# A change to a kernel

A Trainium2 kernel in raw Bass. Each change is traced through the code before it is run; then its result is given, and at the end why.

## The inputs

From the reference program:

~~~python
D_MODEL = 1024
BATCH = 1
SEQ = 2048
DEPTH = 1
DEC_BATCH = 8
DEC_SEQ = 4
PAST_LEN = 16384
PAGE_SIZE = 128
W_A = D_MODEL // 2
HGRN_EXPAND = 128
H_A = W_A // HGRN_EXPAND
DK = HGRN_EXPAND
DV = W_A // H_A
CHUNK = 32
W_B = D_MODEL // 2
POOL_WINDOWS = (2, 4, 8, 16)
N_POOL_GROUPS = len(POOL_WINDOWS)
G_B = W_B // N_POOL_GROUPS
POOL_BUF = max(POOL_WINDOWS) - 1
D_IN = 4 * W_A + 2 * W_B + 2 * D_MODEL
EPS = 1e-6
kernel_name = 'hgrn2_pool_gated_hybrid_step'
_drawn_inputs = setup_inputs
def setup_inputs(seed: int = 0) -> dict:
    key = jax.random.key(seed)
    ks = jax.random.split(key, 14)
    nrm = lambda k, s: jax.random.normal(k, s, jnp.float32)
    return {
        'x_prompt': nrm(ks[0], (BATCH, SEQ, D_MODEL)),
        'x_sample': nrm(ks[1], (DEC_BATCH, DEC_SEQ, D_MODEL)),
        'state_hgrn': 0.5 * nrm(ks[2], (DEPTH, DEC_BATCH, H_A, DK, DV)),
        'state_pool': nrm(ks[3], (DEPTH, DEC_BATCH, POOL_BUF, W_B)),
        'norm_g': 1.0 + 0.02 * nrm(ks[4], (DEPTH, D_MODEL)),
        'w_in': nrm(ks[5], (DEPTH, D_MODEL, D_IN)) * D_MODEL ** -0.5,
        'lb_logits': 0.1 * nrm(ks[6], (DEPTH + 1, W_A)),
        'hgrn_norm_g': 1.0 + 0.02 * nrm(ks[7], (DEPTH, DV)),
        'w_proj_a': nrm(ks[8], (DEPTH, W_A, D_MODEL)) * W_A ** -0.5,
        'w_pool': nrm(ks[9], (DEPTH, N_POOL_GROUPS, G_B, G_B)) * G_B ** -0.5,
        'pool_scale': 1.0 + 0.1 * nrm(ks[10], (DEPTH, W_B)),
        'w_proj_b': nrm(ks[11], (DEPTH, W_B, D_MODEL)) * W_B ** -0.5,
        'w_out': nrm(ks[12], (DEPTH, D_MODEL, D_MODEL)) * D_MODEL ** -0.5,
        'final_norm_g': 1.0 + 0.02 * nrm(ks[13], (D_MODEL,)),
    }
def setup_inputs(seed=0):
    import zlib
    import numpy as np
    out = dict(_drawn_inputs(seed))
    spreads = {}
    factors = {}
    for name, (base, spread) in spreads.items():
        noise = np.random.default_rng([zlib.crc32(name.encode()), seed]).standard_normal(out[name].shape)
        drawn = base * np.exp(spread * noise) if base else spread * noise
        out[name] = __import__('jax').numpy.asarray(drawn.astype(out[name].dtype))
    for name, factor in factors.items():
        out[name] = (out[name] * factor).astype(out[name].dtype)
    return out
~~~

## The kernel

This version passes the check below. Parts that the changes do not touch are left out, as marked.

~~~python
from contextlib import ExitStack
import numpy as np
import concourse.bass as bass
from concourse import mybir
F32 = mybir.dt.float32
F32R = mybir.dt.float32r
U32 = mybir.dt.uint32
ALU = mybir.AluOpType
ACT = mybir.ActivationFunctionType
P = 128
D = 1024
KD = D // P
SEQ = 2048
NB, NT = 8, 4
SAMPLE = NB * NT
T = 416
TILES = (SEQ + SAMPLE) // T
H = 4
G = 4
CHUNK = 32
NG = 3
PT = T - SAMPLE
BUF = 15
WINDOWS = (2, 4, 8, 16)
EPS = 1e-6
QSCALE = float(P) ** -0.5
RAW = 2
RING = 4
AHEAD = RING - 1
EARLY = 4
FIRST = EARLY + 2
UNITS = [(kind, h) for h in range(H) for kind in "fqig"]
# ... lines 33 to 38 left out
NU = len(UNITS)
SLOT = {u: s for s, u in enumerate(UNITS)}
ACCS = []
for _kind, _i in UNITS:
    ACCS += [("ya", _i), ("yb", _i)] if _kind == "y" else [(_kind, _i)]
NA = len(ACCS)
ACC = {a: n for n, a in enumerate(ACCS)}
NZ = 4
LAST_ACC = [ACC[("yb", i)] if kind == "y" else ACC[(kind, i)] for kind, i in UNITS]
MIX_SLOT = {22: 0, 23: 1, 25: 2, 26: 3}
MEANS_SPLIT = {19 + 2 * g: g for g in range(G)}
XSQ_SLOT = {28 + 2 * k: k for k in range(KD)}
XNORM = 46
H_SLOT = {47 + k: k for k in range(KD)}
SCALED = [(kind, i) for kind, i in UNITS if kind in ("f", "q", "g", "b", "ma", "mb")]
# ... lines 54 to 63 left out
        B4_USES.append(("xssq", 0))
B5_USES.append(("yssq", 0))
C_NG, C_GN, C_PS, C_FG, C_LB = 0, 8, 9, 13, 21
C_N = 29
Y_ORDER = [k for _, k in sorted([(4 * h + 13, h) for h in range(H)]
                                + [(s + 0.5, 4 + g) for s, g in MIX_SLOT.items()])]
MASKS = 26
ZEROED = 9
LN_EXP = "natural_log_exp_and_others"
LB_STEPS = 8
KJ = 4
DQ, DG, DR0, DR1, DK, C_FAC = 0, 4, 5, 8, 10, 14
POOL_OUT = 3
RC_FIRST = G + 1
YNORM = 4
def step_kernel(nc, xT, w_all, consts, w_pool, s_in, buf_in, yT, sp_out, pp_out, ss_out, ps_out):
    with ExitStack() as ctx:
        start = (int(nc.sbuf_base) + 63) // 64 * 64
        top = [start]
        def put(name, shape, dt=F32, at=None, parts=P):
            size = 4 * int(np.prod(shape))
            if at is None:
                at = top[0]
                top[0] += (size + 31) // 32 * 32
            return nc.alloc_sbuf_tensor_at(name, [parts, *shape], dt, offset=at)
        def region(size):
            at = top[0]
            top[0] += (size + 31) // 32 * 32
            return at
        B = 4 * T
        BS = (B + 255) // 256 * 256
        def begin_at(offset):
            top[0] += (offset - top[0]) % 256
# ... lines 97 to 104 left out
        def pad(name, shape):
            assert 4 * int(np.prod(shape)) <= BS - B
            return put(name, shape, F32, pads.pop())
# ... lines 108 to 144 left out
        ysq = [put(f"ysq{i}", [T], F32, r3 + i * B) for i in range(2)]
        yacc = put("yacc", [T], F32, r3 + 6 * B)
        yrs = put("yrs", [T], F32, r3 + 8 * B)
# ... lines 148 to 152 left out
        sqh = put("sqh", [T], F32R, sqh_at)
        sql = {n: put(f"sql_{n}", [T], F32R, at) for n, at in (("head", hg[names.index("osq")]), ("x", xacc_at),
                                                               ("y", r3 + 6 * B))}
        xrs = xsq[0]
        xr_at = region(KD * B)
        xres = put("xres", [KD, T], F32, xr_at)
# ... lines 159 to 181 left out
        EXT = BUF + T
# ... lines 183 to 190 left out
        cst = pad("cst", [C_N])
# ... lines 192 to 197 left out
        ones_r = put("ones_r", [P], F32R)
        ident = put("ident", [P])
        lb = pad("lb", [8, H])
        eps_t = pad("eps_t", [1])
# ... lines 202 to 205 left out
        Z = [ctx.enter_context(nc.psum_tensor(f"Z{i}", [P, 512], F32)) for i in range(NZ)]
        B4, B5, B6, B7 = [ctx.enter_context(nc.psum_tensor(f"B{i}", [P, 512], F32)) for i in range(4, 8)]
        def sem(name):
            return ctx.enter_context(nc.semaphore(name))
# ... lines 210 to 216 left out
        acc_done, tv_done, tk_done, sc_done = sem("acc_done"), sem("tv_done"), sem("tk_done"), sem("sc_done")
        p_done, o_done, ssq_done, mix_done = sem("p_done"), sem("o_done"), sem("ssq_done"), sem("mix_done")
        xssq_done, yssq_done = sem("xssq_done"), sem("yssq_done")
        whi_made, sq_made, sg_made, sb_made = sem("whi_made"), sem("sq_made"), sem("sg_made"), sem("sb_made")
        logf_made, exp_made, osq_made, rst_made = sem("logf_made"), sem("exp_made"), sem("osq_made"), sem("rst_made")
        xsq_made, xrs_made, hhi_made = sem("xsq_made"), sem("xrs_made"), sem("hhi_made")
        yhi_made, mhi_made, ysq_made, yrs_made = sem("yhi_made"), sem("mhi_made"), sem("ysq_made"), sem("yrs_made")
        lbe_made = sem("lbe_made")
        wlo_made, kin_made, b_made, d_made = sem("wlo_made"), sem("kin_made"), sem("b_made"), sem("d_made")
        q_made, s_made, s0_copied, og_made = sem("q_made"), sem("s_made"), sem("s0_copied"), sem("og_made")
        t1_made, ylo_made, rc_used, pooled_made = sem("t1_made"), sem("ylo_made"), sem("rc_used"), sem("pooled_made")
        hist_kept, ybm_made, mlo_made = sem("hist_kept"), sem("ybm_made"), sem("mlo_made")
        h32_made, hlo_made, y_made, vms_made = sem("h32_made"), sem("hlo_made"), sem("y_made"), sem("vms_made")
        lb_made, zeroed, ptmp_made = sem("lb_made"), sem("zeroed"), sem("ptmp_made")
        wph_made, wplo_made, pmh_made, pml_made = sem("wph_made"), sem("wplo_made"), sem("pmh_made"), sem("pml_made")
        x0_summed, gained, scaled = sem("x0_summed"), sem("gained"), sem("scaled")
        kj_made, dq_made, ktm_made, vtm_made = sem("kj_made"), sem("dq_made"), sem("ktm_made"), sem("vtm_made")
        ssplit, xsplit, ysplit = sem("ssplit"), sem("xsplit"), sem("ysplit")
        ssplit_hi, xsplit_hi, ysplit_hi = sem("ssplit_hi"), sem("xsplit_hi"), sem("ysplit_hi")
        k_made, win_made, merged = sem("k_made"), sem("win_made"), sem("merged")
        xacc_made, yacc_made, masks = sem("xacc_made"), sem("yacc_made"), sem("masks")
        y_made_pool = sem("y_made_pool")
        z_read = [sem(f"z_read{i}") for i in range(NZ)]
        b4_read, b5_read = sem("b4_read"), sem("b5_read")
        def first(t):
            return isinstance(t, int) and t == 0
        def rows(g, j):
            r = 3 - j if g == 1 else j
            return slice(r * CHUNK, (r + 1) * CHUNK)
        def nth(t, per, i):
            return t * per + (i + 1)
        def acc_ready(t, kind, i):
            return nth(t, NA, ACC[(kind, i)])
        def z_bank(kind, i):
            return Z[ACC[(kind, i)] % NZ]
        def z_sem(kind, i):
            return z_read[ACC[(kind, i)] % NZ]
        def z_done(t, kind, i):
            return nth(t, NA // NZ, ACC[(kind, i)] // NZ)
        def b4_done(t, use, h):
            return nth(t, len(B4_USES), B4_USES.index((use, h))) + 1
        def b5_done(t, use, h):
            return nth(t, len(B5_USES), B5_USES.index((use, h)))
        def raw(t, n):
            return wraw0[n - RAW] if first(t) and RAW <= n < EARLY else wraw[n % RAW]
        def raw_landed(engine, t, n):
            if first(t) and n < RAW:
                engine.wait_ge(w_landed[n], 16)
            elif first(t) and n < EARLY:
                engine.wait_ge(w0_landed[n - RAW], 16)
            else:
                engine.wait_ge(w_landed[n % RAW], 16 * (t * (NU // RAW) + n // RAW))
        def s_value(t, last, h, i):
            return t * 4 * H + h * (NG + NB if last else 4) + i + 1
        def p_value(t, last, h, i):
            return t * H + h * (3 if last else 1) + i + 1
        def win_value(t, last, g, level, sample=False):
            before = sum(range(1, g + 1)) * (2 if last else 1)
            return t * 10 + before + (2 * level + sample if last else level) + 1
        def pooled_value(t, last, g):
            return t * G + g + 1
        block = ctx.enter_context(nc.Block())
        @block.sync
        def _(sp):
            for i in range(4):
                sp.dma_start(xin[:, 2 * i:2 * i + 2, :], xT[0, :, 2 * i:2 * i + 2, :]).then_inc(x0_landed[i], 16)
                if i == 0:
                    sp.dma_start(cst[:], consts).then_inc(cst_landed, 16)
                if i < RAW:
                    sp.dma_start(wraw[i][:], w_all[i]).then_inc(w_landed[i], 16)
# ... lines 287 to 292 left out
            def tile(t, last):
                for s in range(NU):
# ... lines 295 to 317 left out
                            sp.dma_start(s0[h][:], s_in[h + 2]).then_inc(s0_landed[h], 16)
                    if s == 32:
                        if last:
                            sp.wait_ge(snew_stored, 16 * H)
                        else:
                            sp.wait_ge(y_stored, t * 16)
                        sp.dma_start(xres[:], xT[t]).then_inc(xres_landed, 16)
                if last:
                    sp.dma_start(sp_out, carry[:]).then_inc(ends_stored, 16)
                    sp.wait_ge(ybm_made, nth(t, G, G - 1))
                    sp.dma_start(pp_out, ext[:, :, PT:PT + BUF]).then_inc(ends_stored, 16)
                    sp.dma_start(ps_out, exts[:, :, :, NT:NT + BUF]).then_inc(ends_stored, 16)
                    parts = [(POOL_OUT, POOL_OUT + 2), (0, 2), (POOL_OUT + 2, KD - 1), (KD - 1, KD), (2, POOL_OUT)]
                    for lo, hi in parts:
                        if hi <= POOL_OUT:
                            sp.wait_ge(y_made_pool, hi)
                        else:
                            sp.wait_ge(y_made, t * KD + hi - POOL_OUT)
                        sp.dma_start(yT[t, :, lo:hi, :], xres[:, lo:hi, :]).then_inc(y_stored, 16)
                    sp.wait_ge(ends_stored, 48)
                    sp.wait_ge(snew_stored, 16 * H)
                    sp.wait_ge(y_stored, 16 * (TILES - 1 + len(parts)))
            def y_store(t):
                sp.wait_ge(y_made, nth(t, KD, KD - 1))
                sp.dma_start(yT[t], xres[:]).then_inc(y_stored, 16)
            tile(0, False)
            with sp.Fori(1, TILES - 1) as t:
                tile(t, False)
            tile(TILES - 1, True)
        @block.tensor
        def _(pe):
            def three(out, parts, k_rhs, first, final):
                (wh, wl), (xh, xl) = parts, k_rhs
                pe.matmul(out, wh, xh, start=first, stop=False)
                pe.matmul(out, wh, xl, start=False, stop=False)
                return pe.matmul(out, wl, xh, start=False, stop=final)
            def small(t, last, s):
                for h in range(H):
                    base = 4 * h
                    if s == base + 12:
                        pe.wait_ge(ssplit, nth(t, H, h))
                        pe.wait_ge(b4_read, b4_done(t, "ssq", h) - 1)
                        sum_squares(B4, "head").then_inc(ssq_done, 1)
                    if s == base + 6:
                        pe.wait_ge(z_sem("i", h), z_done(t, "i", h))
                        if not h:
                            pe.wait_ge(ybm_made, t * G)
                        elif last:
                            pe.wait_ge(s_made, s_value(t, last, h - 1, NG + NB - 1))
# ... lines 367 to 369 left out
                    if s == base + 7:
                        pe.wait_ge(kj_made, nth(t, KJ * H, KJ * h + KJ - 1))
                        if not h:
                            pe.wait_ge(ybm_made, t * G)
                        elif last:
                            pe.wait_ge(s_made, s_value(t, last, h - 1, NG + 3))
# ... lines 376 to 391 left out
                        pe.matmul(B4[0:SAMPLE, PT:T], e2[:, PT:T], e1[:, PT:T], start=True,
                                  stop=True).then_inc(sc_done, 1)
                    if s == base + 8:
                        pe.wait_ge(ktm_made, nth(t, H, h))
# ... lines 396 to 398 left out
                        if not last:
                            mm = pe.matmul(B6[:, 3 * P:4 * P], ktm[:, 3, :], vtm[:, 3, :], start=True, stop=True)
                        mm.then_inc(p_done, 1)
                        if last:
                            pe.wait_ge(vms_made, 2 * h + 1)
# ... lines 404 to 410 left out
                if s in MIX_SLOT:
# ... lines 412 to 418 left out
                    else:
                        pe.wait_ge(ybm_made, nth(t, G, g - 2))
                    three((B6, B7)[g % 2][:, 0:T], (wph[:, g, :], wplo[:, g, :]),
                          (pooled_hi[g % 2][:], pooled_lo[g % 2][:]), True, True).then_inc(mix_done, 1)
                if s == XNORM and not last:
                    pe.wait_ge(b4_read, b4_done(t, "xssq", 0) - 1)
                    pe.wait_ge(xsplit, t + 1)
                    sum_squares(B4, "x").then_inc(xssq_done, 1)
                if s == YNORM and not first(t):
                    y_squares(t - 1, False)
            def transposes(bank, src, done, rest):
                for g in range(NG):
                    pe.transpose(bank[:, g * P:(g + 1) * P], src[:, g * P:(g + 1) * P], ident[:])
                pe.transpose(bank[0:SAMPLE, 3 * P:4 * P], rest[:, PT:T], ident[:]).then_inc(done, 1)
            def sample_products(bank, v):
                pe.matmul(bank[:], ktm[:, 3, :], v[:], start=True, stop=True).then_inc(p_done, 1)
            def y_squares(t, last):
                pe.wait_ge(ysplit, t + 1)
                pe.wait_ge(b5_read, b5_done(t, "yssq", 0) - 1)
                mm = sum_squares(B5, "y", not last)
                if last:
                    pe.wait_ge(ysq_made, nth(t, KD, KD - 1))
                    mm = pe.matmul(B5[:, 0:T], ones_r[:].bitcast(F32), ysq[(KD - 1) % 2][:], start=False, stop=True)
                mm.then_inc(yssq_done, 1)
            def sum_squares(bank, what, final=True):
                pe.matmul(bank[:, 0:T], ones_r[:], sqh[:], start=True, stop=False)
                return pe.matmul(bank[:, 0:T], ones_r[:], sql[what][:], start=False, stop=final)
            def outputs(t, last, h):
                pe.wait_ge(b4_read, b4_done(t, "scores", h))
                pe.wait_ge(b5_read, b5_done(t, "o", h) - 1)
                for g in range(3):
                    c = slice(g * P, (g + 1) * P)
                    pe.matmul(B5[:, c], vtm[:, g, :], at_sb[:, c], start=(g == 0), stop=False,
                              skip_group_check=True)
                a3 = ats[:] if last else at_sb[:, PT:T]
                pe.matmul(B5[:, PT:T], vtm[:, 3, :], a3, start=False, stop=False,
# ... lines 455 to 465 left out
                if last:
                    pe.wait_ge(s0_landed[h % 2], 16 * (h // 2 + 1))
                    for b in range(NB):
                        c = PT + b * NT
                        mm = pe.matmul(B5[:, c:c + NT], s0[h % 2][:, b, :], q2[h % 2][:, c:c + NT],
                                       start=False, stop=(b == NB - 1), skip_group_check=True)
                mm.then_inc(o_done, 1)
            def product(t, s, acc, blocks):
                opened(t, acc)
                out = Z[ACC[acc] % NZ][:, 0:T]
                for i, (k, hi, lo, ready, value) in enumerate(blocks):
                    if ready is not None:
                        pe.wait_ge(ready, value)
                    mm = part(s, out, k, hi, lo, i == 0, i == len(blocks) - 1)
                mm.then_inc(acc_done, 1)
            def opened(t, acc):
                n = ACC[acc]
                pe.wait_ge(z_read[n % NZ], t * (NA // NZ) + n // NZ)
            def part(s, out, k, hi, lo, first, final):
                c = slice(k * P, (k + 1) * P)
                return three(out, (whi[s % RING][:, c], wlo[s % RING][:, c]), (hi[:], lo[:]), first, final)
# ... lines 487 to 496 left out
                        def ready(k):
                            return (ylo_made, nth(t, 8, Y_ORDER.index(k))) if i == 0 else (None, None)
# ... lines 499 to 521 left out
            def first_unit():
                out = Z[0][:, 0:T]
                pe.wait_ge(whi_made, 1)
                for k in range(KD):
                    c = slice(k * P, (k + 1) * P)
                    pe.wait_ge(hhi_made, k + 1)
                    pe.matmul(out, whi[0][:, c], hhi[k][:], start=(k == 0), stop=False)
                    pe.wait_ge(hlo_made, k + 1)
                    pe.matmul(out, whi[0][:, c], hlo[k][:], start=False, stop=False)
                    if k:
                        first_low(out, k - 1, False)
                first_low(out, KD - 1, True).then_inc(acc_done, 1)
            def first_low(out, k, final):
                if k == 0:
                    pe.wait_ge(wlo_made, 1)
                return pe.matmul(out, wlo[0][:, k * P:(k + 1) * P], hhi[k][:], start=False, stop=final)
            def x_squares():
                for i in range(2):
                    pe.wait_ge(x0_summed, KD - 3 + i)
                    mm = pe.matmul(B4[:, 0:T], ones_r[:].bitcast(F32), h0[i][:], start=(i == 0), stop=(i == 1))
                mm.then_inc(xssq_done, 1)
# ... lines 543 to 549 left out
        def _(act):
            def split(t, n):
                raw_landed(act, t, n)
                act.activation(whi[n % RING][:], raw(t, n)[:], ACT.Copy).then_inc(whi_made, 1)
            def x_square(t, k):
                if k == 0:
                    act.wait_ge(xin_landed, 16 * t + 16)
                if k >= 3:
                    act.wait_ge(xacc_made, nth(t, KD - 1, k - 3))
                act.activation(xacc[:] if k == 0 else xsq[k % 2][:], xin[:, k, :],
                               ACT.Square).then_inc(xsq_made, 1)
            def x_norm(value, out):
                act.wait_ge(xssq_done, value)
                act.activation(out[:], B4[:, 0:T], ACT.Ln, bias=eps_t[:], scale=1.0 / D).then_inc(b4_read, 1)
            def x_norm_exp(value, b4_value, out):
                act.wait_ge(b4_read, b4_value)
                act.activation(out[:], out[:], ACT.Exp, scale=-0.5).then_inc(xrs_made, 1)
            def h_hi(value, k):
                act.wait_ge(h32_made, (value - 2) * KD + k + 1)
                act.activation(hhi[k][:], h32[k % 2][:], ACT.Copy).then_inc(hhi_made, 1)
            def sigmoid(t, kind, i, out, done):
                if first(t):
                    act.wait_ge(scaled, SCALED.index((kind, i)) + 1)
                else:
                    act.wait_ge(acc_done, acc_ready(t, kind, i))
                act.activation(out[:], z_bank(kind, i)[:, 0:T], ACT.Sigmoid).then_inc(done, 1)
            def decays(t, last, h):
                act.wait_ge(z_sem("f", h), z_done(t, "f", h))
                act.activation(logf[:], sf[h % 2][:], ACT.Ln, bias=lb0[:, h:h + 1],
                               scale=oml[:, h:h + 1]).then_inc(logf_made, 1)
                act.wait_ge(b_made, nth(t, H, h))
                act.activation(e3[h % 2][:], bc[:], ACT.Exp).then_inc(exp_made, 1)
                act.wait_ge(d_made, nth(t, 2 * H, 2 * h))
                act.activation(e1[:], dd[:], ACT.Exp).then_inc(exp_made, 1)
                act.activation(e2[:], dd[:], ACT.Exp, scale=-1.0).then_inc(exp_made, 1)
                act.wait_ge(d_made, nth(t, 2 * H, 2 * h + 1))
                act.activation(e4[:], dl[:], ACT.Exp).then_inc(exp_made, 1)
            def head_norm(t, h):
                act.wait_ge(ssq_done, nth(t, H, h))
                act.activation(rst[:], B4[:, 0:T], ACT.Ln, bias=eps_t[:], scale=1.0 / P).then_inc(b4_read, 1)
                act.wait_ge(b4_read, b4_done(t, "ssq", h))
                act.activation(rst[:], rst[:], ACT.Exp, scale=-0.5).then_inc(rst_made, 1)
            def tile(t, last):
                for s in range(NU):
# ... lines 594 to 598 left out
                    for h in range(H):
# ... lines 600 to 617 left out
                        if s == 4 * h + 9:
                            act.wait_ge(o_done, nth(t, H, h))
                            act.activation(osq[:], B5[:, 0:T], ACT.Square).then_inc(osq_made, 1)
                            act.activation(o_sb[:], B5[:, 0:T], ACT.Copy).then_inc(b5_read, 1)
                        if s == 4 * h + 13:
                            act.wait_ge(og_made, nth(t, H, h))
# ... lines 624 to 632 left out
                    for g in range(G):
                        if s == 17 + 2 * g and not first(t):
                            act.wait_ge(acc_done, acc_ready(t, "u", g))
                            act.wait_ge(hist_kept, t * G)
                            z = z_bank("u", g)
# ... lines 638 to 661 left out
                    if s in MIX_SLOT:
                        g = MIX_SLOT[s]
                        act.wait_ge(ybm_made, nth(t, G, g))
                        act.activation(yhi[4 + g][:], bg[g % 3][:], ACT.Copy).then_inc(yhi_made, 1)
                    kind, j = UNITS[s - 1] if s else (None, 0)
# ... lines 667 to 672 left out
                    if s == XNORM and not last:
                        act.preload_act_table_set(LN_EXP)
                        x_norm(t + 2, xrs)
                        x_norm_exp(t + 2, b4_done(t, "xssq", 0), xrs)
                    if kind == "y":
                        act.wait_ge(merged, nth(t, KD, j))
                        act.activation(mhi[j][:], mA[j % 2][:], ACT.Copy).then_inc(mhi_made, 1)
                    if s in H_SLOT and not last:
                        h_hi(t + 2, H_SLOT[s])
                    if kind == "out":
                        y_square(t, j)
                if last:
                    y_square(t, KD - 1)
                    act.preload_act_table_set(LN_EXP)
                    y_norm(t)
            def y_norm(t):
                act.wait_ge(yssq_done, t + 1)
                act.activation(yrs[:], B5[:, 0:T], ACT.Ln, bias=eps_t[:], scale=1.0 / D).then_inc(b5_read, 1)
                act.wait_ge(b5_read, b5_done(t, "yssq", 0))
                act.activation(yrs[:], yrs[:], ACT.Exp, scale=-0.5).then_inc(yrs_made, 1)
            def y_square(t, j):
                act.wait_ge(z_sem("out", j), z_done(t, "out", j))
                if j >= 3:
                    act.wait_ge(yacc_made, nth(t, KD - 1, j - 3))
                act.activation(yacc[:] if j == 0 else ysq[j % 2][:], xres[:, j, :], ACT.Square).then_inc(ysq_made, 1)
            act.preload_act_table_set(LN_EXP)
            act.wait_ge(zeroed, ZEROED)
            act.wait_ge(cst_landed, 16)
            def weighted_hi(k):
                act.wait_ge(x0_landed[k // 2], 16)
                act.activation(hhi[k][:], xin[:, k, :], ACT.Copy,
                               scale=cst[:, C_NG + k:C_NG + k + 1]).then_inc(hhi_made, 1)
            def square(k):
                act.activation(h0[k][:], xin[:, k, :], ACT.Square).then_inc(xsq_made, 1)
            weighted_hi(0)
            weighted_hi(1)
# ... lines 709 to 719 left out
            act.wait_ge(lb_made, 3)
            act.activation(lb[:, 3:5], lb[:, 3:5], ACT.Exp).then_inc(lbe_made, 1)
            for n in range(3, FIRST):
                if n >= RING:
                    act.wait_ge(acc_done, n - RING + 1)
                split(0, n)
            x_norm(1, xrs0)
# ... lines 727 to 733 left out
        def _(dve):
            def split(t, n):
                dve.wait_ge(whi_made, nth(t, NU, n))
                dve.tensor_tensor(wlo[n % RING][:], raw(t, n)[:], whi[n % RING][:].bitcast(F32),
                                  ALU.subtract).then_inc(wlo_made, 1)
            def h_block(value, k):
                if k == 0:
                    dve.wait_ge(xrs_made, value)
                if 2 <= k < KD:
                    dve.wait_ge(hlo_made, (value - 1) * KD + k - 1)
                if k < KD:
                    dve.scalar_tensor_tensor(out=h32[k % 2][:], in0=xin[:, k, :],
                                             scalar=cst[:, C_NG + k:C_NG + k + 1], in1=xrs[:], op0=ALU.mult,
                                             op1=ALU.mult).then_inc(h32_made, 1)
                if k:
                    dve.wait_ge(hhi_made, (value - 1) * KD + k)
                    dve.tensor_tensor(hlo[k - 1][:], h32[(k - 1) % 2][:], hhi[k - 1][:].bitcast(F32),
                                      ALU.subtract).then_inc(hlo_made, 1)
            def gated(t, kind, i, out, made, scalar):
                dve.wait_ge(made, nth(t, 4, i))
                dve.scalar_tensor_tensor(out=out[:], in0=z_bank(kind, i)[:, 0:T], scalar=scalar, in1=out[:],
                                         op0=ALU.mult, op1=ALU.mult).then_inc(z_sem(kind, i), 1)
# ... lines 756 to 789 left out
            def chunk_decay(h):
                return e3[h % 2][:, 0:PT].rearrange("p (g j n) -> p g j n", g=NG, n=CHUNK)[:, :, :, CHUNK - 1]
            def scores(t, last, h):
                dve.wait_ge(sc_done, nth(t, H, h))
                dve.wait_ge(o_done, t * H + h)
                if h == 0:
                    dve.wait_ge(s_made, t * H * 4)
                dve.tensor_copy(s_all[:, 0, :], carry[:, h, :]).then_inc(s0_copied, 1)
                dve.copy_predicated(at_sb[:, 0:PT], cmask[:].bitcast(U32).rearrange("p a b -> p (a b)"),
                                    B4[:, 0:PT])
                out3, mask3 = (ats[0:SAMPLE, :], cmask_s[0:SAMPLE]) if last else (
                    at_sb[0:SAMPLE, PT:T], cmask[0:SAMPLE, 0:1, 0:SAMPLE])
                dve.copy_predicated(out3, mask3.bitcast(U32).rearrange("p a b -> p (a b)"),
                                    B4[0:SAMPLE, PT:T]).then_inc(b4_read, 1)
            def decayed_keys(t, h):
                dve.wait_ge(k_made, nth(t, 2 * H, 2 * h + 1))
                k2 = e4[:, 0:PT].rearrange("p (g j n) -> p g j n", g=NG, n=CHUNK)
                q = q2[h % 2][:, 0:PT].rearrange("p (g j n) -> p g j n", g=NG, n=CHUNK)
                def decayed(out, src, factors):
                    dve.tensor_tensor(out, src, factors.unsqueeze(len(src.shape) - 1).broadcast_to(list(src.shape)),
                                      ALU.mult).then_inc(kj_made, 1)
                decayed(qr0[:], q[:, :, 1:4, :], dec[:, :, DR0:DR0 + 3])
                decayed(qr1[:], q[:, :, 2:4, :], dec[:, :, DR1:DR1 + 2])
                end = dec[:, :, DK + 3:DK - 1:-1]
                decayed(kj4[:, 0:NG:2], k2[:, 0:NG:2], end[:, 0:NG:2])
                decayed(kj4[:, 1, ::-1], k2[:, 1], end[:, 1])
            def update(t, last, h, g):
                if g == 0:
                    dve.wait_ge(p_done, p_value(t, last, h, 0))
                else:
                    dve.wait_ge(s_made, s_value(t, last, h, g - 1))
                s_in = s_all[:, g, :] if g else carry[:, h, :]
                s_out = carry[:, h, :] if g == (NG - 1 if last else NG) else s_all[:, g + 1, :]
                decay = dec[:, g, DG:DG + 1] if g < NG else e3[h % 2][:, T - 1:T]
                dve.scalar_tensor_tensor(out=s_out, in0=s_in, scalar=decay, in1=B6[:, g * P:(g + 1) * P],
                                         op0=ALU.mult, op1=ALU.add).then_inc(s_made, 1)
            def updates(t, last, h):
                for g in range(NG if last else NG + 1):
                    update(t, last, h, g)
                if last:
                    for b in range(4):
                        sample_update(t, h, b)
            def sample_update(t, h, b):
                if b % 4 == 0:
                    dve.wait_ge(p_done, p_value(t, True, h, 1 + b // 4))
                if b == 0:
                    dve.wait_ge(s0_landed[h % 2], 16 * (h // 2 + 1))
                    if h:
                        dve.wait_ge(snew_stored, 16 * h)
                e = PT + b * NT + NT - 1
                dve.scalar_tensor_tensor(out=snew[min(h, 1)][:, b, :], in0=s0[h % 2][:, b, :], scalar=e3[h % 2][:, e:e + 1],
                                         in1=(B7, B6)[b // 4][:, (b % 4) * P:(b % 4 + 1) * P], op0=ALU.mult,
                                         op1=ALU.add).then_inc(s_made, 1)
# ... lines 843 to 864 left out
            def merge(t, j):
                for acc, gate, out, n in (("ya", gA, mA, 0), ("yb", gB, mB, 1)):
                    dve.wait_ge(acc_done, acc_ready(t, acc, j))
                    dve.wait_ge(z_sem("m" + acc[1], j), z_done(t, "m" + acc[1], j))
                    dve.tensor_tensor(out[j % 2][:], z_bank(acc, j)[:, 0:T], gate[j % 3][:],
                                      ALU.mult).then_inc(z_sem(acc, j), 1)
            def merged_rest(t, j):
                dve.wait_ge(mhi_made, nth(t, KD, j))
                dve.tensor_tensor(mlo[j][:], mA[j % 2][:], mhi[j][:].bitcast(F32), ALU.subtract).then_inc(mlo_made, 1)
            def residual(t, j):
                if j == 0:
                    dve.wait_ge(xres_landed, 16 * t + 16)
                dve.wait_ge(acc_done, acc_ready(t, "out", j))
                dve.tensor_tensor(xres[:, j, :], z_bank("out", j)[:, 0:T], xres[:, j, :],
                                  ALU.add).then_inc(z_sem("out", j), 1)
            def tile(t, last):
                for s in range(NU):
# ... lines 882 to 911 left out
                    for h in range(H):
                        if s == 4 * h + 1:
                            dve.wait_ge(z_sem("f", h), z_done(t, "f", h))
                            dve.tensor_scalar(kin[h % 2][:], sf[h % 2][:], noml[:, h:h + 1], oml[:, h:h + 1],
                                              ALU.mult, ALU.add).then_inc(kin_made, 1)
                        if s == 4 * h + 2:
                            gated(t, "q", h, qf[h % 2], sq_made, QSCALE)
# ... lines 919 to 970 left out
                    if s in MIX_SLOT:
                        g = MIX_SLOT[s]
                        dve.wait_ge(mix_done, nth(t, G, g))
                        dve.wait_ge(z_sem("b", g), z_done(t, "b", g))
                        dve.tensor_tensor(bg[g % 3][:], (B6, B7)[g % 2][:, 0:T], bg[g % 3][:],
                                          ALU.mult).then_inc(ybm_made, 1)
                        dve.wait_ge(yhi_made, nth(t, 8, Y_ORDER.index(4 + g)))
                        dve.tensor_tensor(ylo[4 + g][:], bg[g % 3][:], yhi[4 + g][:].bitcast(F32),
                                          ALU.subtract).then_inc(ylo_made, 1)
                    if kind == "y":
                        merged_rest(t, j)
                    if kind == "out":
                        residual(t, j)
                        if last and 2 <= j < 2 + POOL_OUT:
                            dve.wait_ge(ysq_made, nth(t, KD, j - 2))
                            dve.tensor_scalar(xres[:, j - 2, :], xres[:, j - 2, :], cst[:, C_FG + j - 2:C_FG + j - 1],
                                              None, ALU.mult).then_inc(gained, 1)
                    if s in H_SLOT and not last:
                        h_block(t + 2, H_SLOT[s])
                        if H_SLOT[s] == KD - 1:
                            h_block(t + 2, KD)
                    if s == 27 and not last:
                        for g in range(G):
                            ins = dve.memset(rc[:, g, :], 1.0 / WINDOWS[g])
                        ins.then_inc(rc_used, 1)
                if last:
                    y_split(t, True)
                    residual(t, KD - 1)
                    output(t, range(POOL_OUT, KD))
            def y_split(t, last):
                dve.wait_ge(yacc_made, nth(t, KD - 1, KD - 3 if last else KD - 2))
                if last:
                    dve.wait_ge(ssq_done, nth(t, H, H - 1))
                else:
                    dve.wait_ge(xssq_done, t + 2)
                split_squares(yacc, "y", (ysplit_hi, ysplit), t + 1)
            def split_squares(src, what, made, value):
                dve.tensor_copy(sqh[:], src[:]).then_inc(made[0], 1)
                dve.wait_ge(made[0], value)
                dve.tensor_tensor(sql[what][:], src[:], sqh[:].bitcast(F32), ALU.subtract).then_inc(made[1], 1)
            def output(t, blocks):
                dve.wait_ge(yrs_made, t + 1)
                for j in blocks:
                    dve.scalar_tensor_tensor(out=xres[:, j, :], in0=xres[:, j, :],
                                             scalar=cst[:, C_FG + j:C_FG + j + 1], in1=yrs[:], op0=ALU.mult,
                                             op1=ALU.mult).then_inc(y_made, 1)
            zero = [ext[:, :, 0:BUF], carry[:], at_sb[:], ats[:], fac[:], ktm[:, 3, :], vtm[:, 3, :]]
            for z in zero:
                dve.memset(z, 0.0).then_inc(zeroed, 1)
            dve.memset(eps_t[:], EPS).then_inc(zeroed, 1)
            dve.wait_ge(masks, 1)
            dve.tensor_copy(ones_r[:], ones[:]).then_inc(zeroed, 1)
            l0, l1 = cst[:, C_LB:C_LB + H], cst[:, C_LB + H:C_LB + 2 * H]
            dve.wait_ge(cst_landed, 16)
# ... lines 1025 to 1028 left out
            def weighted_lo(k):
                dve.wait_ge(hhi_made, k + 1)
                dve.scalar_tensor_tensor(out=hlo[k][:], in0=xin[:, k, :], scalar=cst[:, C_NG + k:C_NG + k + 1],
                                         in1=hhi[k][:].bitcast(F32), op0=ALU.mult,
                                         op1=ALU.subtract).then_inc(hlo_made, 1)
            def scale(kind, i):
                if kind in ("y", "out"):
                    return
                z = z_bank(kind, i)[:, 0:T]
                dve.wait_ge(acc_done, acc_ready(0, kind, i))
                if kind == "i":
                    v, zv, r = [a.rearrange("p (g j n) -> p g j n", g=NG, n=CHUNK)
# ... lines 1041 to 1046 left out
                else:
                    dve.tensor_tensor(z, z, xrs0[:], ALU.mult).then_inc(scaled, 1)
            def bounds():
                dve.wait_ge(lbe_made, 1)
                dve.tensor_tensor(lb[:, 6], lb[:, 3], lb[:, 4], ALU.add).then_inc(lb_made, 1)
                dve.wait_ge(lb_made, 4)
                dve.reciprocal(lb[:, 7], lb[:, 6]).then_inc(lb_made, 1)
                dve.wait_ge(lb_made, 5)
                dve.tensor_tensor(lb[:, 0], lb[:, 3], lb[:, 7], ALU.mult).then_inc(lb_made, 1)
                dve.wait_ge(lb_made, 6)
                dve.tensor_scalar(lb[:, 1], lb[:, 0], -1.0, 1.0, ALU.mult, ALU.add).then_inc(lb_made, 1)
                dve.wait_ge(lb_made, 7)
                dve.tensor_scalar(lb[:, 2], lb[:, 1], -1.0, None, ALU.mult).then_inc(lb_made, 1)
            def counts():
                for g in range(G):
                    dve.tensor_scalar(rc[:, g, :], rc[:, g, :], float(WINDOWS[g]), None, ALU.min).then_inc(rc_used, 1)
                dve.wait_ge(rc_used, G)
                dve.reciprocal(rc[:], rc[:]).then_inc(rc_used, 1)
# ... lines 1065 to 1090 left out
        def _(pool):
            count = [0]
            def step(ins):
                ins.then_inc(masks, 1)
                count[0] += 1
                pool.wait_ge(masks, count[0])
            def x_sum(t, k):
                pool.wait_ge(xsq_made, (t + 1) * KD + k + 1)
                if k > 1:
                    pool.wait_ge(xacc_made, nth(t, KD - 1, k - 2))
                pool.tensor_tensor(xacc[:], xacc[:], xsq[k % 2][:], ALU.add).then_inc(xacc_made, 1)
            def y_sum(t, j):
                pool.wait_ge(ysq_made, nth(t, KD, j))
                if j > 1:
                    pool.wait_ge(yacc_made, nth(t, KD - 1, j - 2))
                pool.tensor_tensor(yacc[:], yacc[:], ysq[j % 2][:], ALU.add).then_inc(yacc_made, 1)
            def wins(level):
                return lambda lo, hi: (pa, pb)[level % 2][:, lo:hi]
            def windows(t, last, g):
# ... lines 1110 to 1114 left out
                for level in range(g + 1):
# ... lines 1116 to 1123 left out
                    else:
                        src = wins(level - 1)
                        a, b = src(first, BUF + n), src(first - w, BUF + n - w)
                    pool.tensor_tensor(wins(level)(first, BUF + n), a, b, ALU.add).then_inc(win_made, 1)
                    if last:
                        e = BUF + NT
                        if level == 0:
                            a, b = exts[:, g, :, first:e], exts[:, g, :, first - w:e - w]
                        else:
                            ss = (pas, pbs)[(level - 1) % 2]
                            a, b = ss[:, :, first:e], ss[:, :, first - w:e - w]
                        pool.tensor_tensor((pas, pbs)[level % 2][:, :, first:e], a, b, ALU.add).then_inc(win_made, 1)
            def tile(t, last):
                for s in range(NU):
# ... lines 1138 to 1146 left out
                    for g in range(G):
                        if s == 17 + 2 * g:
                            windows(t, last, g)
                    kind, j = UNITS[s - 1] if s else (None, 0)
                    if kind == "y":
                        pool.wait_ge(z_sem("yb", j), z_done(t, "yb", j))
                        pool.wait_ge(z_sem("ya", j), z_done(t, "ya", j))
                        pool.tensor_tensor(mA[j % 2][:], mA[j % 2][:], mB[j % 2][:], ALU.add).then_inc(merged, 1)
                    if s in XSQ_SLOT and not last and XSQ_SLOT[s]:
                        x_sum(t, XSQ_SLOT[s])
                    if kind == "out" and j:
                        y_sum(t, j)
                if last:
                    pool.wait_ge(gained, POOL_OUT)
                    pool.wait_ge(yrs_made, t + 1)
                    for j in range(POOL_OUT):
                        pool.tensor_tensor(xres[:, j, :], xres[:, j, :], yrs[:], ALU.mult).then_inc(y_made_pool, 1)
            for value, m in ((1.0, ones[:]), (0.0, ident[:]), (1.0, cmask[:]), (1.0, cmask_s[:]), (1.0, bmask[:]),
                             (1.0, smask[:]), (1.0, smask_s[:]), (0.0, fset[:])):
                step(pool.memset(m, value))
            step(pool.affine_select(out=ident[:], in_=ident[:], compare_op=ALU.not_equal, fill=1.0, base=0,
                                    pattern=[[-1, P]], channel_multiplier=1))
            for at in (DQ, DR0, DR1, DK):
                step(pool.memset(fset[:, :, at:at + 1], 1.0))
            step(pool.memset(smask[:].rearrange("p (c n) -> p c n", n=CHUNK)[:, :, 0:1], 0.0))
            step(pool.memset(smask_s[:].rearrange("p (c n) -> p c n", n=NT)[:, :, 0:1], 0.0))
            step(pool.affine_select(out=cmask[:], in_=cmask[:], compare_op=ALU.is_ge, fill=0.0, base=0,
                                    pattern=[[0, NG], [1, P]], channel_multiplier=-1))
            step(pool.memset(cmask[:, 1, :], 1.0))
# ... lines 1176 to 1195 left out
def column_block(w, c):
    k = w.shape[0] // P
    return w[:, c:c + P].reshape(k, P, P).transpose(1, 0, 2).reshape(P, k * P)
def kernel(x_prompt, x_sample, state_hgrn, state_pool, norm_g, w_in, lb_logits, hgrn_norm_g, w_proj_a, w_pool,
# ... lines 1200 to 1228 left out
    args = [nc.dram_tensor(n, v.shape, mybir.dt.from_np(v.dtype), kind="ExternalInput").ap()
            for n, v in arrays.items()]
    args += [nc.dram_tensor(n, v, F32, kind="ExternalOutput").ap() for n, v in outs.items()]
# ... lines 1232 to 1243 left out
~~~

## The check

Each version is built for the chip and then run in the instruction-level simulator with its race detector on. The run must end, and the outputs must be finite and agree with the reference within bounds. A version can fail by a data race, a semaphore race, a deadlock, NaN or inf, wrong values, a read of memory that it has not written, or a refusal by the build. The simulator fills memory that was never written with NaN and refuses most reads of bytes that still belong to an earlier tile. The race detector takes semaphore waits and drains, with what follows from them, as order. Queue order serves between TensorE's matmuls and transposes, except in the row-tile case below; on another engine it does not order a compute instruction's write after an earlier compute instruction's read, whatever the distance. It also counts as data races, when nothing orders them, two engines on one PSUM bank and 32-partition quadrant, reads included; two matmuls from different row tiles of one tiling mode into one bank and quadrant; and two Pool instructions in which different Q7 cores both read or both write the same 16 partitions, the cores being counted from each operand's start partition. A wait on an engine's compute instruction covers its earlier compute instructions. Most reads of SBUF or PSUM bytes last written under another tensor's name are refused, padding included.

## Change 1, to the kernel above

~~~diff
--- before.py
+++ after.py
@@ -73,7 +73,7 @@
 LB_STEPS = 8
 KJ = 4
 DQ, DG, DR0, DR1, DK, C_FAC = 0, 4, 5, 8, 10, 14
-POOL_OUT = 3
+TAIL = [slice(0, T // 2), slice(T // 2, T)]
 RC_FIRST = G + 1
 YNORM = 4
 def step_kernel(nc, xT, w_all, consts, w_pool, s_in, buf_in, yT, sp_out, pp_out, ss_out, ps_out):
@@ -229,13 +229,13 @@
         h32_made, hlo_made, y_made, vms_made = sem("h32_made"), sem("hlo_made"), sem("y_made"), sem("vms_made")
         lb_made, zeroed, ptmp_made = sem("lb_made"), sem("zeroed"), sem("ptmp_made")
         wph_made, wplo_made, pmh_made, pml_made = sem("wph_made"), sem("wplo_made"), sem("pmh_made"), sem("pml_made")
-        x0_summed, gained, scaled = sem("x0_summed"), sem("gained"), sem("scaled")
+        x0_summed, scaled, tail_read = sem("x0_summed"), sem("scaled"), sem("tail_read")
         kj_made, dq_made, ktm_made, vtm_made = sem("kj_made"), sem("dq_made"), sem("ktm_made"), sem("vtm_made")
         ssplit, xsplit, ysplit = sem("ssplit"), sem("xsplit"), sem("ysplit")
         ssplit_hi, xsplit_hi, ysplit_hi = sem("ssplit_hi"), sem("xsplit_hi"), sem("ysplit_hi")
         k_made, win_made, merged = sem("k_made"), sem("win_made"), sem("merged")
         xacc_made, yacc_made, masks = sem("xacc_made"), sem("yacc_made"), sem("masks")
-        y_made_pool = sem("y_made_pool")
+        tail_made, tail_squared, tail_summed = sem("tail_made"), sem("tail_squared"), sem("tail_summed")
         z_read = [sem(f"z_read{i}") for i in range(NZ)]
         b4_read, b5_read = sem("b4_read"), sem("b5_read")
         def first(t):
@@ -327,12 +327,9 @@
                     sp.wait_ge(ybm_made, nth(t, G, G - 1))
                     sp.dma_start(pp_out, ext[:, :, PT:PT + BUF]).then_inc(ends_stored, 16)
                     sp.dma_start(ps_out, exts[:, :, :, NT:NT + BUF]).then_inc(ends_stored, 16)
-                    parts = [(POOL_OUT, POOL_OUT + 2), (0, 2), (POOL_OUT + 2, KD - 1), (KD - 1, KD), (2, POOL_OUT)]
+                    parts = [(0, 2), (2, 4), (4, 6), (6, 7), (7, KD)]
                     for lo, hi in parts:
-                        if hi <= POOL_OUT:
-                            sp.wait_ge(y_made_pool, hi)
-                        else:
-                            sp.wait_ge(y_made, t * KD + hi - POOL_OUT)
+                        sp.wait_ge(y_made, t * KD + hi)
                         sp.dma_start(yT[t, :, lo:hi, :], xres[:, lo:hi, :]).then_inc(y_stored, 16)
                     sp.wait_ge(ends_stored, 48)
                     sp.wait_ge(snew_stored, 16 * H)
@@ -436,10 +433,13 @@
                 pe.wait_ge(ysplit, t + 1)
                 pe.wait_ge(b5_read, b5_done(t, "yssq", 0) - 1)
                 mm = sum_squares(B5, "y", not last)
-                if last:
-                    pe.wait_ge(ysq_made, nth(t, KD, KD - 1))
-                    mm = pe.matmul(B5[:, 0:T], ones_r[:].bitcast(F32), ysq[(KD - 1) % 2][:], start=False, stop=True)
-                mm.then_inc(yssq_done, 1)
+                if not last:
+                    mm.then_inc(yssq_done, 1)
+                else:
+                    for i, c in enumerate(TAIL):
+                        pe.wait_ge(tail_squared, i + 1)
+                        pe.matmul(B5[:, c], ones_r[:].bitcast(F32), ysq[(KD - 1) % 2][:, c], start=False, stop=True,
+                                  skip_group_check=True).then_inc(tail_summed, 1)
             def sum_squares(bank, what, final=True):
                 pe.matmul(bank[:, 0:T], ones_r[:], sqh[:], start=True, stop=False)
                 return pe.matmul(bank[:, 0:T], ones_r[:], sql[what][:], start=False, stop=final)
@@ -682,9 +682,19 @@
                     if kind == "out":
                         y_square(t, j)
                 if last:
-                    y_square(t, KD - 1)
                     act.preload_act_table_set(LN_EXP)
-                    y_norm(t)
+                    for i, c in enumerate(TAIL):
+                        act.wait_ge(tail_made, i + 1)
+                        if i == 0:
+                            act.wait_ge(yacc_made, nth(t, KD - 1, KD - 4))
+                        act.activation(ysq[(KD - 1) % 2][:, c], xres[:, KD - 1, c], ACT.Square).then_inc(tail_squared, 1)
+                    for i, c in enumerate(TAIL):
+                        act.wait_ge(tail_summed, i + 1)
+                        act.activation(yrs[:, c], B5[:, c], ACT.Ln, bias=eps_t[:], scale=1.0 / D).then_inc(tail_read, 1)
+                    for i, c in enumerate(TAIL):
+                        act.wait_ge(tail_read, i + 1)
+                        ins = act.activation(yrs[:, c], yrs[:, c], ACT.Exp, scale=-0.5)
+                    ins.then_inc(yrs_made, 1)
             def y_norm(t):
                 act.wait_ge(yssq_done, t + 1)
                 act.activation(yrs[:], B5[:, 0:T], ACT.Ln, bias=eps_t[:], scale=1.0 / D).then_inc(b5_read, 1)
@@ -981,10 +991,6 @@
                         merged_rest(t, j)
                     if kind == "out":
                         residual(t, j)
-                        if last and 2 <= j < 2 + POOL_OUT:
-                            dve.wait_ge(ysq_made, nth(t, KD, j - 2))
-                            dve.tensor_scalar(xres[:, j - 2, :], xres[:, j - 2, :], cst[:, C_FG + j - 2:C_FG + j - 1],
-                                              None, ALU.mult).then_inc(gained, 1)
                     if s in H_SLOT and not last:
                         h_block(t + 2, H_SLOT[s])
                         if H_SLOT[s] == KD - 1:
@@ -995,8 +1001,11 @@
                         ins.then_inc(rc_used, 1)
                 if last:
                     y_split(t, True)
-                    residual(t, KD - 1)
-                    output(t, range(POOL_OUT, KD))
+                    dve.wait_ge(acc_done, acc_ready(t, "out", KD - 1))
+                    for c in TAIL:
+                        dve.tensor_tensor(xres[:, KD - 1, c], z_bank("out", KD - 1)[:, c], xres[:, KD - 1, c],
+                                          ALU.add).then_inc(tail_made, 1)
+                    output(t, range(KD))
             def y_split(t, last):
                 dve.wait_ge(yacc_made, nth(t, KD - 1, KD - 3 if last else KD - 2))
                 if last:
@@ -1156,11 +1165,6 @@
                         x_sum(t, XSQ_SLOT[s])
                     if kind == "out" and j:
                         y_sum(t, j)
-                if last:
-                    pool.wait_ge(gained, POOL_OUT)
-                    pool.wait_ge(yrs_made, t + 1)
-                    for j in range(POOL_OUT):
-                        pool.tensor_tensor(xres[:, j, :], xres[:, j, :], yrs[:], ALU.mult).then_inc(y_made_pool, 1)
             for value, m in ((1.0, ones[:]), (0.0, ident[:]), (1.0, cmask[:]), (1.0, cmask_s[:]), (1.0, bmask[:]),
                              (1.0, smask[:]), (1.0, smask_s[:]), (0.0, fset[:])):
                 step(pool.memset(m, value))
~~~

### Trace

1. The hunks, in order.
- Constants: `POOL_OUT` goes and `TAIL = [slice(0, T // 2), slice(T // 2, T)]` comes, that is columns 0:208 and 208:416.
- Semaphores: `gained` and `y_made_pool` go. `tail_read`, `tail_made`, `tail_squared` and `tail_summed` come.
- SP: the last tile's `parts` become (0,2), (2,4), (4,6), (6,7), (7,8), all waiting on `y_made`.
- TensorE: in `y_squares` for the last tile, the closing matmul on B5 is split into two halves, each incrementing `tail_summed`.
- ScalarE: the last `y_square` and `y_norm` are replaced by Square, Ln and Exp in halves over `ysq[1]`, B5 and `yrs`.
- DVE: the `gained` multiplies go. The last `residual` is split into halves, and `output` covers all eight blocks.
- Pool: its three output multiplies on `xres` go.

2. Names. `gained` and `y_made_pool` were waited on in Pool's tail and in SP's parts loop. Both waits leave together with their increments. In the printed lines `POOL_OUT` has no remaining use. Parts of kernel, tile and others are left out, so no more is claimed there. The net gain is two semaphores.

3. SP's counts. With TILES = 5, the last t is 4. Each earlier tile must give `y_made` KD = 8 increments, as `y_store` waits for `nth(t, KD, KD - 1)`. On entry the count is therefore 32. `output(t, range(KD))` adds 8, one per block in order 0..7. The waits are 34, 36, 38, 39 and 40, all reachable, and each covers exactly the blocks that its DMA reads. There are still five parts, so `16 * (TILES - 1 + len(parts))` = 144 matches 4 whole stores and 5 parts.

4. Can a removed increment starve a wait? The old `y_square(t, 7)` incremented `ysq_made` to 40. Its waiters were the PE tail, now on `tail_squared`, DVE's `gained` multiplies, now removed, and `y_sum`. Pool takes `kind, j = UNITS[s - 1]`, which reaches out-block 6 at s = NU-1, so its largest value is 39. `residual(t, 7)` incremented `z_sem("out", 7)`, and its waiter was that same removed `y_square`. `yssq_done` and `b5_read` at t = 4 were awaited in `y_norm`, which is no longer called for the last tile. No printed waiter is stranded.

5. DVE's halves. `dve.wait_ge(acc_done, acc_ready(t, "out", KD - 1))` precedes both reads of the Z bank. Block 7 is the last accumulator, so no later printed product writes that bank. `xres_landed` was awaited at j = 0. The two writes are disjoint, and ScalarE's read of half i waits for `tail_made` i+1. While DVE writes 208:416 of `xres[:, 7]`, ScalarE may read 0:208, which is different bytes in SBUF. That is clean.

6. Does the Square overwrite `ysq[1]` too early? Its previous reader is `y_sum(5)`, the fifth `yacc_made` increment of the tile. The wait is `nth(t, KD - 1, KD - 4)` = 28 + 5 = 33, which is that increment. ScalarE's own write of block 5 precedes that sum through `ysq_made`. Only i = 0 waits, and the second Square follows it on the same queue behind that wait. Closed.

7. Does `yacc` hold the right terms? `y_split` for the last tile waits for `nth(t, 7, 5)` = 34, after `y_sum(6)`. It sums blocks 0..6, and block 7 comes through the two half matmuls. The arithmetic is complete. Each half adds with `start=False` onto columns that the `start=True` matmul over 0:416 has already set, so it accumulates.

8. Progress across engines. DVE gives `ysplit`, then `tail_made` 1 and 2. ScalarE squares both halves, giving `tail_squared` 1 and 2. PE, after the split sums, issues the half matmuls, giving `tail_summed` 1 and 2. ScalarE does the Lns (`tail_read` 1, 2), the Exps, then `yrs_made`. DVE then outputs. There is no cycle.

9. The B5 bank. A [128, 512] fp32 tensor is one 2 KiB bank, so 0:208 and 208:416 share that bank in all four quadrants. PE's half 0 waits for `tail_squared` 1 and increments `tail_summed` to 1. PE's half 1 waits only for `tail_squared` 2. ScalarE's Ln on half 0 is

`act.wait_ge(tail_summed, i + 1)` with i = 0, then `act.activation(yrs[:, c], B5[:, c], ACT.Ln, ...)`.

Is that Ln ordered with PE's matmul into `B5[:, 208:416]`?

10. In one direction, the Ln would need to follow that matmul, but it waits for `tail_summed` 1, which is met by matmul 0 alone. In the other direction, the matmul would need a wait on something after the Ln. Its only wait is `tail_squared` 2, incremented by the second Square, which ScalarE issues before the Ln. `tail_read` is waited on by ScalarE only. So nothing orders matmul 1 against Ln 0 in either direction. On a likely timeline both Squares are done, matmul 0 finishes, and matmul 1 streams its 208 columns while Ln 0 starts reading the bank.

11. Do disjoint columns rescue it? The Trainium skill's page "PSUM — Partial Sum Buffer" states that TensorE writing and ScalarE reading one bank × quadrant raises `PSUM_COLLISION` even at disjoint columns, and that guarding must be by bank. The check counts the same pair as a data race. `skip_group_check=True` concerns the accumulation-group test and adds no wait.

12. The remaining places. Ln 1 waits for `tail_summed` 2, after all PE work on B5. Each Exp waits for `tail_read` of its half before rewriting `yrs` in place. `yrs_made` sits on the last Exp, and that wait covers the engine's earlier instructions, the first Exp included. `output` then rewrites `xres` after ScalarE's Squares and after DVE's own residual writes, which `tail_made` 2 ties into the chain. The fp32 operands `ones_r[:].bitcast(F32)` and `ysq[1][:, c]` are of the kind used before, sliced at 832 bytes, which is aligned to 4.

13. Weighing. The counts, buffers and arithmetic hold, and no hang appears. The one fault is the unordered pair on bank B5 in the last tile, PE's second half matmul against ScalarE's first Ln. It needs no rare schedule, since no wait exists on either side. The forecast is a data race by PSUM bank conflict.

Verdict before the run: it fails with a data race (chance of passing: 4 in 100).

### Result

The version failed with a data race.

~~~text
PsumBankConflict: PSUM bank conflict (core 0): Activation READ(B5) and the earlier PE WRITE(B5) both use PSUM bank 5, partitions 0-31, and nothing orders them: the earlier instruction is PE instruction #7714 and engine Activation is only synchronized with PE instructions through #7713.
Prior Instruction I-6361 :  PE Matmult wait:S[tail_squared]>=2 out=[dt.float32@B5_set+208:[[512, 128], [1, 208]]] in=[dt.float32@ysq1_163_set+208:[[416, 128], [1, 208]], dt.float32@ones_r_214_set:[[128, 128], [1, 128]]] start_tensor_calc=False stop_tensor_calc=True tile_size=(128, 128) tile_position=(0, 0)  update:S[tail_summed]++1
Current Instruction I-7999 : ACT Activation wait:S[tail_summed]>=1 out=[dt.float32@yrs_165_set:[[416, 128], [1, 208]]] in=[dt.float32@B5_set:[[512, 128], [1, 208]], dt.float32@eps_t_217_set:[[1, 128], [1, 1]], 0.0009765625, 0] func=ActivationFunctionType.Ln  update:S[tail_read]++1
~~~

## Trying a fix

Steps 9 to 11 found this fault. PE #7714, I-6361, is the second half matmul, waiting for `tail_squared` 2 and writing `B5` from column 208. I-7999 is ScalarE's first `Ln`, whose wait for `tail_summed` 1 reaches only #7713, the first half. Both use bank 5.

~~~diff
--- before.py
+++ after.py
@@ -690,5 +690,5 @@
                         act.activation(ysq[(KD - 1) % 2][:, c], xres[:, KD - 1, c], ACT.Square).then_inc(tail_squared, 1)
                     for i, c in enumerate(TAIL):
-                        act.wait_ge(tail_summed, i + 1)
+                        act.wait_ge(tail_summed, len(TAIL))
                         act.activation(yrs[:, c], B5[:, c], ACT.Ln, bias=eps_t[:], scale=1.0 / D).then_inc(tail_read, 1)
                     for i, c in enumerate(TAIL):
~~~

Both `Ln` instructions now start after `tail_summed` 2, so every PE access to `B5` precedes them. PE needs only `tail_squared` 2, which ScalarE issues earlier, so no cycle arises and no count changes. The halves of the add, Square, matmul, `Ln` and `Exp` remain; only PE and ScalarE no longer share the bank at the same time. The remaining risk is a later fault hidden behind this one, such as the half-width closing of the sum. Chance of passing: 91 in 100.

The patched version stopped with an error in the simulator.

~~~text
RuntimeError: Attempt to read from psum tensor B5 but that data is in the middle of an accumulation group. 
~~~

### A second try, on top of the first

The first cause was right and the bank conflict is no longer reported; a fault that it hid now shows. The message says that `B5` is read in the middle of an accumulation group; it names no instruction. In the last tile `sum_squares(B5, "y", not last)` opens a group over 0:416 with `start=True` and, with `final` False, leaves it open. Change 1 gave its closing to two half matmuls with `stop=True` and `skip_group_check=True`, where one tracked full-width matmul had closed it. Likely such matmuls do not count for the group, so the first `Ln` finds it open. A tracked matmul has to close it. Closing at `sql["y"]` does so over the columns that were opened.

~~~diff
--- before.py
+++ after.py
@@ -433,5 +433,5 @@
                 pe.wait_ge(ysplit, t + 1)
                 pe.wait_ge(b5_read, b5_done(t, "yssq", 0) - 1)
-                mm = sum_squares(B5, "y", not last)
+                mm = sum_squares(B5, "y")
                 if not last:
                     mm.then_inc(yssq_done, 1)
~~~

The full-width group now opens and closes in `sum_squares`. The stop flag leaves the written bits set, so both halves with `start=False` still add block 7, and both `Ln` instructions wait for `tail_summed` 2. No count, wait or buffer changes. The risk is that the simulator treats skipped matmuls after a closed group differently, by refusing or overwriting; `outputs` also sends such `start=False` matmuls, which makes refusal unlikely. Chance of passing: 86 in 100.

The patched version passed the check.

The pass confirms that the two edits together suffice; the patched version was not run on a chip. The wait cures the race and gives up the overlap of the first `Ln` with the second half matmul. The stop flag alone only satisfies the group test, as it has no effect on hardware; the halves' `skip_group_check=True` stays. "PE needs only `tail_squared` 2" is false: `y_squares` first waits for `ysplit` and `b5_read`. No run tested the stop-flag edit alone.

## Why change 1 failed

The deciding rule stands in the check and in the Trainium skill's page "PSUM — Partial Sum Buffer": exclusion goes by bank and 32-partition quadrant. The original kernel had one closing matmul, and `act.wait_ge(yssq_done, t + 1)` followed all of it. That matmul also closed the group that `sum_squares` had opened. The runs show a second rule, which is the simulator's: PSUM data may not be read while its tracked group is open. The hardware allows a synchronised read of a partial sum. The runs bear out that the skipped halves did not close it.

A chip is exposed too (not run): the page records that a TensorE write overlapping a ScalarE read at disjoint columns raises `PSUM_COLLISION`, with wrong data for the reader.

The trace in hindsight. The forecast of a data race was right, and steps 9 to 11 decided it. Step 13's "The one fault" was too strong: with the race gone, the first try met an accumulation group left open. Step 11 read `skip_group_check=True` rightly as adding no wait, but did not ask what then closes the group. Recounted: `y_made` 34, 36, 38, 39, 40; `y_stored` 144; `yacc_made` 33 and 34; byte offset 832. All hold. Step 4's 39 for Pool and step 5's last accumulator lean on the partly left-out `UNITS`, and step 8's progress on left-out slots. The patched version keeps the `y_made` and `xres` lines and the Squares into `ysq` unchanged and ran to its end, so the check accepts them.

To carry over. When one PSUM result is split into column pieces so that a reader can start early, check that every matmul into that bank is ordered by waits before or after the read, or that each piece has its own bank; disjoint columns do not separate two engines. Check too, for the simulator, that a tracked matmul still closes an accumulation group that a tracked matmul opened, before anything reads it.
